# A change to a kernel

A Trainium2 kernel in raw Bass. Each change is traced through the code before it is run; then its result is given, and at the end why.

## The inputs

From the reference program:

~~~python
D_MODEL = 1024
BATCH = 1
SEQ = 512
DEPTH = 1
HEAD_DIM = 64
DIL_GROUPS = ((128, 1), (512, 4), (2048, 16))
DIL_HEADS_PER_GROUP = 4
N_DIL_HEADS = DIL_HEADS_PER_GROUP * len(DIL_GROUPS)
N_SB_HEADS = 8
DIL_WIDTH = N_DIL_HEADS * HEAD_DIM
DIL_OUT_WIDTH = DIL_HEADS_PER_GROUP * HEAD_DIM
SB_WIDTH = N_SB_HEADS * HEAD_DIM
D_FF = 4 * D_MODEL
BLOCK = 128
RMS_EPS = 1e-6
NEG_INF = -1e30
IN_COLS = 3 * DIL_WIDTH + 3 * SB_WIDTH + 2 * D_MODEL
SPLITS = (DIL_WIDTH, 2 * DIL_WIDTH, 3 * DIL_WIDTH,
          3 * DIL_WIDTH + SB_WIDTH, 3 * DIL_WIDTH + 2 * SB_WIDTH, 3 * DIL_WIDTH + 3 * SB_WIDTH,
          3 * DIL_WIDTH + 3 * SB_WIDTH + D_MODEL)
CHUNK = 64
N_META = 16
EPS = 1e-6
POOL_WIDTH = 512
POOL_GROUPS = 4
POOL_GROUP_DIM = POOL_WIDTH // POOL_GROUPS
POOL_WINDOWS = (2, 4, 8, 16)
GLA_HEADS = 4
GLA_DK = 64
GLA_DV = 128
GLA_KEY = GLA_HEADS * GLA_DK
GLA_VAL = GLA_HEADS * GLA_DV
GLA_GATE_RANK = 16
GLA_TAU = 16.0
D_FF_2 = 4 * D_MODEL
def setup_inputs(seed=0):
    out = dict(first_inputs(seed))
    for name, value in second_inputs(seed + 1).items():
        if name != "x":
            out[name + "_2"] = value
    return out
def setup_inputs(seed=0):
    import zlib
    import numpy as np
    out = dict(_drawn_inputs(seed))
    spreads = {}
    factors = {'norm_mix_g': 4.122,
     'b_gate': 8.0,
     'b_gate_2': 3.797,
     'gla_norm_2': 4.107,
     'norm_mlp_g': 4.287}
    for name, (base, spread) in spreads.items():
        noise = np.random.default_rng([zlib.crc32(name.encode()), seed]).standard_normal(out[name].shape)
        drawn = base * np.exp(spread * noise) if base else spread * noise
        out[name] = __import__('jax').numpy.asarray(drawn.astype(out[name].dtype))
    for name, factor in factors.items():
        out[name] = (out[name] * factor).astype(out[name].dtype)
    return out
~~~

## The kernel

This version passes the check below. Parts that the changes do not touch are left out, as marked.

~~~python
from contextlib import ExitStack
import concourse.bass as bass
from concourse import mybir
F32 = mybir.dt.float32
F32R = mybir.dt.float32r
I32 = mybir.dt.int32
BF16 = mybir.dt.bfloat16
U32 = mybir.dt.uint32
ALU = mybir.AluOpType
ACT = mybir.ActivationFunctionType
AX_X = mybir.AxisListType.X
P = 128
DM = 1024
KT = DM // P
S1 = 512
# ... lines 16 to 21 left out
D_FF = 4 * DM
CHUNKS = D_FF // DM
NEG = -1.0e30
EPS = 1.0e-6
HB = 256
B11, T1, T2_, T3, T4, B21, B22 = range(7)
# ... lines 28 to 55 left out
def make_loads():
# ... lines 57 to 68 left out
    wide("w_in", 3 * DIL_W + 3 * SB_W + DM, 8)
# ... lines 70 to 74 left out
    for c in range(CHUNKS):
        wide("mlp_in", c * DM, 8)
# ... lines 77 to 89 left out
    wide("w_in_2", 2064 + DM, 8)
# ... lines 91 to 94 left out
    for c in range(CHUNKS):
        wide("mlp_in_2", c * DM, 8)
# ... lines 97 to 129 left out
def build(nc, d):
# ... lines 131 to 133 left out
    for p, (_, _, kt, n, t) in enumerate(loads):
        for i in range(n):
            slab[t + i] = (p, i, kt, n)
    def weight_view(name, at, kt, cols):
        if name == "pool_mix":
            return d["w_pool_mix_2"][0].rearrange("g c e -> c g e")
        if name in ("mlp_out", "mlp_out_2"):
            c, i = at
            w = d["w_mlp_out" if name == "mlp_out" else "w_ff2_2"][0]
            return w[c * DM:(c + 1) * DM, i * 256:(i + 1) * 256].rearrange("(k p) n -> p k n", p=P)
# ... lines 144 to 148 left out
    with ctx:
        def sb(name, shape, dt=F32):
            return ctx.enter_context(nc.sbuf_tensor(name, shape, dt))
        def sem(name):
            return ctx.enter_context(nc.semaphore(name))
# ... lines 154 to 156 left out
        raw = sb("raw", [P, 2, 2 * DM])
        wh, wl = sb("wh", [P, 2, DM], F32R), sb("wl", [P, 2, DM], F32R)
# ... lines 159 to 171 left out
        with nc.sbuf_tensor("arena", [P, AR], F32) as arena:
            pass
        with ExitStack() as inner:
            Hl = inner.enter_context(nc.sbuf_tensor("Hl", [P, 4, 7 * HB], F32R))
            Sh = inner.enter_context(nc.sbuf_tensor("Sh", [P, 3 * S1], F32R))
            Sl = inner.enter_context(nc.sbuf_tensor("Sl", [P, 3 * S1], F32R))
            zf = inner.enter_context(nc.sbuf_tensor("zf", [P, 2048 + 3072 + 2304 + 1280], F32))
        W2h, W2l = sb("W2h", [P, KT, DM], F32R), sb("W2l", [P, KT, DM], F32R)
        late = sb("late", [P, 3 * DM])
        ps = ctx.enter_context(nc.psum_tensor("ps", [P, 8, 512], F32))
# ... lines 182 to 204 left out
        Vs = [SQ[:, :, :].rearrange("p a b -> p (a b)")[:, 0:DM].rearrange("p (c x) -> p c x", c=4),
              F[:, :, :].rearrange("p a b -> p (a b)")[:, 0:DM].rearrange("p (c x) -> p c x", c=4)]
# ... lines 207 to 241 left out
        raw2, g_row = late[:, 0:2 * DM], late[:, 2 * DM:3 * DM]
# ... lines 243 to 250 left out
        w_landed = [sem("w_landed0"), sem("w_landed1")]
# ... lines 252 to 255 left out
        hi_ready, lo_ready = sem("hi_ready"), sem("lo_ready")
        slab_done, evac_done = sem("slab_done"), sem("evac_done")
# ... lines 258 to 287 left out
            sem("gu_psum"), sem("u_ready"), sem("u_abs"), sem("u_exp"), sem("u_ln"), sem("la_ready"),
            sem("bs_ready"), sem("ebe_ready"))
        vr_psum, vr_copied = sem("vr_psum"), sem("vr_copied")
        d_ready, d_abs, d_exp, qk_ready, mm_done, sc_done = (
            sem("d_ready"), sem("d_abs"), sem("d_exp"), sem("qk_ready"), sem("mm_done"), sem("sc_done"))
        kn_psum, kn_copied, kv_psum, st_done = sem("kn_psum"), sem("kn_copied"), sem("kv_psum"), sem("st_done")
        o_step, o_sq, o_ms, o_sqrt, o_rstd, o_copied, o_turned = (
            sem("o_step"), sem("o_sq"), sem("o_ms"), sem("o_sqrt"), sem("o_rstd"), sem("o_copied"),
            sem("o_turned"))
        win_done = sem("win_done")
# ... lines 298 to 305 stand in the diff
            sem("hid_sq"), sem("t_diff"), sem("t4_diff"), sem("hid_hi"), sem("hid_lo"))
        w2_landed, w2_slot, w2_hi, w2_lo, g_landed = (
            sem("w2_landed"), sem("w2_slot"), sem("w2_hi"), sem("w2_lo"), sem("g_landed"))
        y_sq, y_low, y_eps_ready, y_ms, y_sqrt, y_rstd = (
            sem("y_sq"), sem("y_low"), sem("y_eps_ready"), sem("y_ms"), sem("y_sqrt"), sem("y_rstd"))
        y_left, y_right, out_done = sem("y_left"), sem("y_right"), sem("out_done")
        def dense_psum(t, kind):
            if kind == ONE:
                return ps[:, t % 2, :]
            bank = 2 * ((t + 1) % 2)
# ... lines 316 to 324 left out
            return ap.rearrange("p (a b) -> p a b", a=2) if kind == ALL else ap
        def flat(bank):
            return ps[:, bank:bank + 2, :].rearrange("p a b -> p (a b)")
        def width(kind):
            return S2 if kind == ALL else S1
        def raw_half(p_slot, half, kt, n):
            return raw[:, p_slot, 0:kt * n * P].rearrange("p (k n) -> p k n", k=kt)[
                :, :, half * P:(half + 1) * P]
        T_TOK = T2_MLP + 16 * (CHUNKS - 1) + 8
        W2_AT = {2: (0,), 3: (1,), 5: (2,), 6: (3, 4), 7: (5,)}
# ... lines 335 to 348 stand in the diff
            buf = AA if which == ONE else BB
            return buf[:, :, :, :].rearrange("p a k n -> p (a k n)")[:, 0:4 * 7 * HB].rearrange("p (k n) -> p k n", k=4)
        def hidden_part(t, k, b, n=1):
            return t[:, k, b * HB:(b + n) * HB]
        def so_far(which, per_chunk):
            return per_chunk * (CHUNKS - 1) if which == REAL else 0
        def quarter(p, o, kappa):
            return raw[:, p % 2, :].rearrange("p (k n) -> p k n", k=KT)[:, 4 * kappa:4 * kappa + 4, o * P:(o + 1) * P]
        def lower_pair(p):
# ... lines 358 to 360 left out
        def blk(ap):
            return ap.rearrange("p (k n) -> p k n", k=4)
        def pair_banks(q):
            base = 4 * (q % 2)
            return base + 2, base, base + 3, base + 1
# ... lines 366 to 379 left out
        def lr_slab(col):
            return w_slab(wh, T2_LR % 2, KT)[:, :, col:col + 16]
# ... lines 382 to 419 left out
        MLPS = {ONE: (T_MLP, N_HID, first_mlp), REAL: (T2_MLP, N2_HID, second_mlp)}
        block = ctx.enter_context(nc.Block())
        @block.sync
        def _(sp):
# ... lines 424 to 445 left out
            def mlp_loads(which, w1, w2):
                t0, _, p0 = MLPS[which]
                with sp.Fori(0, CHUNKS - 1) as c:
                    for i in range(8):
                        sp.wait_ge(lo_ready, t0 + 16 * c + 2 * i - 2)
                        if i < 4:
                            src = w1[:, bass.ds(c * DM + i * 256, 256)]
                        else:
                            src = w2[bass.ds(c * DM, DM), (i - 4) * 256:(i - 3) * 256]
# ... lines 455 to 477 left out
            def load_w2(i, landed):
                w2 = d["w_ff2_2"][0][(CHUNKS - 1) * DM:CHUNKS * DM, i * 256:(i + 1) * 256]
# ... lines 480 to 484 left out
            sp.dma_start(g_row, d["norm_final_2"].rearrange("(o n) -> o n", o=1).to_broadcast([P, DM]))\
# ... lines 486 to 500 left out
        def _(pool):
# ... lines 502 to 511 left out
            def convert_first(q, done):
                pool.wait_ge(w_first[q], 16)
                pool.tensor_copy(first_weights(wh, q), first_raw(q)).then_inc(done, 1)
# ... lines 515 to 540 left out
            def strassen_sums(which):
                t0, _, p0 = MLPS[which]
                pool.memset(mids, 0.0).then_inc(mids_zero, 1)
# ... lines 544 to 551 left out
                pool.tensor_tensor(x[:, :, 0, 1], x[:, :, 0, 1], mids[:, :, 0:HB], ALU.add).then_inc(x_combined, 1)
                pool.tensor_tensor(x[:, :, 1, 0], x[:, :, 1, 0], mids[:, :, 0:HB], ALU.subtract).then_inc(x_combined, 1)
                pool.tensor_tensor(x[:, :, 1, 1], x[:, :, 1, 1], mids[:, :, 0:HB], ALU.subtract).then_inc(x_combined, 1)
                pool.wait_ge(x_combined, n + 3)
                pool.tensor_tensor(x[:, :, 1, 1], x[:, :, 1, 1], mids[:, :, HB:2 * HB], ALU.subtract).then_inc(x_combined, 1)
                pool.wait_ge(x_combined, n + 4)
            def s13_sums(which, c, q):
                w = d["w_mlp_out" if which == ONE else "w_ff2_2"][0]
                u = so_far(which, 4) + 4 * c + q
                S3, S1_ = third(q), first(q)
                rows, cols = w[c * DM:(c + 1) * DM, :], slice(q * 256, (q + 1) * 256)
                right = slice(q * 256 + P, (q + 1) * 256)
# ... lines 564 to 570 stand in the diff
                pool.wait_ge(s13_base, 32 * u + 32)
                for kappa, s in ((0, S3), (1, S1_)):
                    pool.dma_start(blk(sums[:, s]), rows[kappa * S1:(kappa + 1) * S1, right]
                                   .rearrange("(k p) n -> p k n", p=P), accum_op=ALU.add).then_inc(s13_sum[q % 2], 16)
            after(pool.memset(masks[:, :, :], 1.0))
            for i, b in enumerate((32, 16, 8, 4, 2, 1)):
                for h in range(2):
                    v = masks[64 * h:64 * h + 64, i, :].rearrange("p (a b) -> p a b", b=b)
                    after(pool.affine_select(out=v, in_=v, compare_op=ALU.is_ge, fill=0.0, base=0,
                                             pattern=[[-b, CH // b], [0, b]], channel_multiplier=1))
# ... lines 581 to 618 left out
            done = 0
            for g in range(4):
# ... lines 621 to 626 left out
                for k in range(g + 1):
# ... lines 628 to 632 left out
                    done += 1
                    pool.wait_ge(win_done, done)
# ... lines 635 to 638 left out
        def _(act):
            act.dma_start(grow[0:KT, :], d["norm_mix_g"][0].rearrange("(a b) -> a b", b=P)).then_inc(gain_in, 16)
            def convert(t):
# ... lines 642 to 646 left out
                if t >= 2:
                    act.wait_ge(slab_done, t - 1)
                if t == T2_LR:
                    act.activation(lr_slab(0), raw_slab(t)[:, :, 0:16], ACT.Copy).then_inc(hi_ready, 1)
                else:
                    act.activation(w_slab(wh, t % 2, kt), raw_slab(t), ACT.Copy).then_inc(hi_ready, 1)
            def split(n, dst, src):
                act.wait_ge(f_ready, staged(n))
                act.activation(dst, src, ACT.Copy).then_inc(hi_split, 1)
# ... lines 656 to 661 left out
            def feed(norm, n, m, col, kind, dst=None, ready=None):
                if ready is not None:
                    ready()
                if m == KT - 1:
                    square(norm, m, kind)
                act.activation((Ah if dst is None else dst)[:, m, 0:width(kind)], X[:, m, S2 - width(kind):S2],
                               ACT.Copy, scale=vecT[:, col + m:col + m + 1]).then_inc(hi_split, 1)
# ... lines 669 to 677 left out
            def strassen_chunk(which, c):
                t0, _, p0 = MLPS[which]
                Hh, t = hidden_high(which), t0 + 16 * c
                squares, diffs, fourths = (so_far(which, n) + n * c for n in (8, 8, 4))
                pairs, blocks = so_far(which, 4) + 4 * c, so_far(which, 24) + 24 * c
                def slab_weights(j):
                    i = j // 2
                    if j % 2 == 0:
                        act.wait_ge(w_landed[(p0 + i) % 2], landed_count(p0, i) + 64 * c)
                    act.activation(w_slab(wh, j % 2, KT), raw_half((p0 + i) % 2, j % 2, KT, 2), ACT.Copy)\
                       .then_inc(hi_ready, 1)
# ... lines 689 to 703 stand in the diff
                    k = j % 4
                    f = first_half(k)[:, 0:3:2] if j < 4 else second_half[:, 3:5]
                    if j < 6:
                        act.wait_ge(slab_done, t + j + 1)
# ... lines 708 to 713 stand in the diff
                    if j < 4:
                        act.activation(hidden_part(Hh, k, B11, 2), first_half(k)[:, 0:2].rearrange("p b n -> p (b n)"),
                                       ACT.Copy).then_inc(hid_hi, 1)
# ... lines 717 to 731 stand in the diff
                for q in range(4):
                    done = blocks + 6 * q
# ... lines 734 to 749 stand in the diff
                        act.activation(w_slab(wh, 1, KT), raw_half(p0 % 2, 1, KT, 2), ACT.Copy).then_inc(hi_ready, 1)
            def mlp_last():
                t0, n0, w = T_MLP + 16 * (CHUNKS - 1), N_HID, width(ONE)
                for j in range(16):
                    t = t0 + j
                    if j < 7:
                        convert(t + 2)
                    if j < 8:
                        split(n0 + j, Ah[:, j, 0:w], F[:, (n0 + j) % 2, 0:w])
                    else:
# ... lines 760 to 769 left out
                        act.activation(Bh[:, m, META:S2], x, ACT.Copy, scale=gain2[:, m:m + 1])\
                           .then_inc(hi_split, 1)
                        if m == 0:
                            act.activation(Bh[:, :, 0:META], meta2, ACT.Copy).then_inc(meta_hi, 1)
# ... lines 774 to 782 left out
            def w2_high(i):
# ... lines 784 to 787 left out
                act.activation(w2_slab(W2h, i), raw2_half(i), ACT.Copy).then_inc(w2_hi, 1)
            def mlp_tokens():
                for j in range(8):
# ... lines 791 to 794 left out
                    act.activation(Bh[:, j, 0:S1], F[:, (N2_HID + j) % 2, 0:S1], ACT.Copy).then_inc(hi_split, 1)
                    for i in W2_AT.get(j, ()):
                        w2_high(i)
                for g in range(8):
                    a, t = g % 4, T_TOK + g
                    act.wait_ge(slab_done, t + 1)
# ... lines 801 to 806 left out
                    if g >= 4:
# ... lines 808 to 811 left out
                        act.activation(out_tile(a)[:, 0:S1], out_tile(a)[:, 0:S1], ACT.Copy, scale=r).then_inc(y_left, 1)
            act.preload_act_table(ACT.Sqrt)
            act.wait_ge(gain_ready, 1)
            def x_copy(m):
                act.wait_ge(act_ready, N_MIX + m + 1)
                act.activation(X[:, m, META:S2], ps[:, X_BANKS[m % 6], :], ACT.Copy).then_inc(xt_copied_act, 1)
            def x_hi(m):
                act.wait_ge(xt_psum, m + 1)
                act.activation(Ah[:, m, 0:S1], ps[:, X_BANKS[m % 6], :], ACT.Copy,
# ... lines 821 to 834 left out
            for a in range(4):
# ... lines 836 to 841 left out
                act.activation(SQ[:, :, :].rearrange("p a b -> p (a b)")[:, 0:DM], xnat[:, a, :], ACT.Square,
# ... lines 843 to 845 left out
            def v_copy(i, dst):
                act.wait_ge(vtrans_done, i + 1)
                act.activation(dst, ps[:, 6 + i % 2, :].rearrange("p (a b) -> p a b", a=4), ACT.Copy)\
                   .then_inc(vnat_copied, 1)
            for t in range(T_QKV_A + 3, T_GATE_A):
                convert(t + 1)
                if t == T_QKV_A + 9:
                    act.wait_ge(vec_ready, 1)
                    act.activation(halfb[:, :], vecT[:, B_GATE:B_GATE + 16], ACT.Copy, scale=0.5)\
# ... lines 855 to 861 left out
            def dil_exp(u):
                _, jp, _, w, c1 = dil_unit(u)
# ... lines 864 to 870 left out
            def dil_copy(u):
                n, _, _, _, c1 = dil_unit(u)
# ... lines 873 to 876 left out
                act.activation(PT[:, :, 0:ncol], ps[:, 4:6, 0:ncol], ACT.Copy).then_inc(pt_copied, 1)
            def dil_scale(u):
                _, jp, _, w, c1 = dil_unit(u)
                ncol = c1 + 2 * w
                act.wait_ge(rden_done, u + 1)
                for b in range(2):
                    x = 2 * u + b
                    act.activation(Lg[u % 2][:, b, 0:ncol], Lg[u % 2][:, b, 0:ncol], ACT.Copy,
                                   scale=stat[:, 3, x:x + 1]).then_inc(p_norm, 1)
            def oa_hi_copy(k):
                act.wait_ge(pv_done, 2 * k + 2)
                act.activation(oa_view(Bh, 3 - k), oT_view(k), ACT.Copy).then_inc(oa_hi, 1)
# ... lines 889 to 918 left out
            def sb_copy(w):
# ... lines 920 to 923 left out
                act.activation(PTb[:, :, 0:nk], ps[:, 4:6, 0:nk], ACT.Copy).then_inc(sb_pt_copied, 1)
            def ob_hi_copy(k):
                n = 3 - k
                act.wait_ge(sb_pv, 4 * k + 4)
                act.activation(Bh[:, 2:6, n * P:(n + 1) * P],
                               ps[:, ob_bank(n), :].rearrange("p (a b) -> p a b", a=4), ACT.Copy).then_inc(ob_hi, 1)
# ... lines 930 to 971 left out
            def job(what):
# ... lines 973 to 975 left out
                elif kind == "v_rows":
                    h = what[1]
                    act.wait_ge(vr_psum, h + 1)
                    act.activation(Vn[:, 0:4, h * P:(h + 1) * P],
                                   ps[:, 6 + h % 2, :].rearrange("p (m d) -> p m d", m=4), ACT.Copy)\
                       .then_inc(vr_copied, 1)
                    if h == 3:
                        act.wait_ge(vr_psum, 5)
                        act.activation(Vn[0:CH, 4, :], ps[0:CH, 6, :], ACT.Copy).then_inc(vr_copied, 1)
# ... lines 985 to 999 left out
                elif kind == "unit_mm":
                    y = what[1]
                    if U_END <= y < U_START:
                        j = y - U_END
                        act.wait_ge(kn_psum, j + 1)
                        act.activation(Kn[:, j, :], ps[:, 6 + j, :], ACT.Copy).then_inc(kn_copied, 1)
# ... lines 1006 to 1027 left out
            def evac(t):
# ... lines 1029 to 1042 left out
                elif T2_GO <= t < T2_OUT:
                    n = N2_M + t - T2_GO
                    if t == T2_GO:
                        act.wait_ge(slab_done, T2_GO)
# ... lines 1047 to 1066 left out
        def _(dve):
            def convert(t):
# ... lines 1069 to 1072 left out
                if t == T2_LR:
                    dve.tensor_tensor(lr_slab(16), raw_slab(t)[:, :, 0:16], lr_slab(0), ALU.subtract)\
                       .then_inc(lo_ready, 1)
                else:
                    dve.tensor_tensor(w_slab(wl, t % 2, kt), raw_slab(t), w_slab(wh, t % 2, kt), ALU.subtract)\
                       .then_inc(lo_ready, 1)
            def split(n, lo, src, hi):
                dve.wait_ge(hi_split, n + 1)
                dve.tensor_tensor(lo, src, hi, ALU.subtract).then_inc(act_ready, 1)
# ... lines 1082 to 1087 left out
            def feed(norm, n, m, col, kind, hi=None, lo=None):
# ... lines 1089 to 1093 left out
                dve.scalar_tensor_tensor(out=lo[:, m, 0:w], in0=X[:, m, S2 - w:S2], scalar=vecT[:, col + m:col + m + 1],
                                         in1=hi[:, m, 0:w], op0=ALU.mult, op1=ALU.subtract).then_inc(act_ready, 1)
            def stats(norm):
                dve.wait_ge(stat_done, norm + 1)
                dve.tensor_scalar(RS[:, 0:S1], ps[:, 7, :], 1.0 / DM, EPS, ALU.mult, ALU.add).then_inc(ms_ready, 1)
# ... lines 1099 to 1101 left out
            def scaled(t, dst, kind, rows=P):
                scale = RS[0:rows, META:S2] if kind == REAL else RS[0:rows, 0:width(kind)]
                dve.wait_ge(slab_done, t + 1)
                dve.tensor_tensor(tokens(dst, kind), dense_psum(t, kind)[0:rows], tokens(scale, kind), ALU.mult)\
                   .then_inc(evac_done, 1)
            def gated(t, no, g, dst, kind):
                dve.wait_ge(slab_done, t + 1)
# ... lines 1109 to 1111 left out
            def add_half(t, m, kind):
                dve.wait_ge(slab_done, t + 1)
# ... lines 1114 to 1116 left out
            def add_residual(t, ps_t, m, kind):
                dve.wait_ge(slab_done, t + 1)
                dve.tensor_tensor(X[:, m, META:S2], X[:, m, META:S2], dense_psum(ps_t, kind), ALU.add)\
                   .then_inc(evac_done, 1)
            def strassen_chunk(which, c):
                t0, _, p0 = MLPS[which]
                Hh, t = hidden_high(which), t0 + 16 * c
                squares, parts = so_far(which, 8) + 8 * c, so_far(which, 12) + 12 * c
                pairs, blocks = so_far(which, 4) + 4 * c, so_far(which, 24) + 24 * c
                reads = so_far(which, 8) + 8 * c
                def slab_weights(p, slot, count):
                    dve.wait_ge(hi_ready, count)
                    dve.tensor_tensor(w_slab(wl, slot, KT), raw_half(p % 2, slot, KT, 2), w_slab(wh, slot, KT),
                                      ALU.subtract).then_inc(lo_ready, 1)
# ... lines 1131 to 1137 stand in the diff
                def fourth_sum(q):
                    if q > 0:
                        dve.wait_ge(s4_lo, pairs + q)
                    dve.wait_ge(s2_sum, pairs + q + 1)
                    dve.tensor_tensor(blk(sums[:, S4]), quarter(p0 + 4 + q, 0, 1), blk(sums[:, S2_]), ALU.add)                       .then_inc(s4_sum, 1)
                def upper_left(q):
# ... lines 1144 to 1165 stand in the diff
                    dve.wait_ge(slab_done, t + j + 1)
                    if 0 < j < 4:
                        dve.wait_ge(hid_lo, parts + j)
                    if j >= 5:
                        dve.wait_ge(hid_lo, parts + 4 + 2 * k)
                    dve.scalar_tensor_tensor(out=f, in0=halves(dense_psum(t0 + j, which)), scalar=0.0,
                                             in1=halves(RS[:, 0:S1]), op0=ALU.max, op1=ALU.mult).then_inc(evac_done, 1)
                    if j < 6:
                        slab_weights(p0 + (j + 2) // 2, j % 2, t + j + 3)
# ... lines 1175 to 1187 stand in the diff
                    else:
                        h = second_half
                        dve.scalar_tensor_tensor(out=h[:, 0], in0=h[:, 4], scalar=-1.0, in1=first_half(k)[:, 1],
                                                 op0=ALU.mult, op1=ALU.subtract)
                        dve.tensor_tensor(h[:, 1], h[:, 4], first_half(k)[:, 2], ALU.subtract).then_inc(t_diff, 1)
                        dve.wait_ge(t_diff, squares + j + 1)
                        dve.scalar_tensor_tensor(out=h[:, 2], in0=h[:, 0], scalar=-1.0, in1=h[:, 3],
                                                 op0=ALU.mult, op1=ALU.subtract).then_inc(t4_diff, 1)
                        if j == 6:
                            upper_left(0)
# ... lines 1198 to 1210 stand in the diff
                    g1, g2, g3, g4 = pair_banks(q)
# ... lines 1212 to 1219 stand in the diff
                    dve.wait_ge(blk_done, done + 4)
                    dve.wait_ge(mid_read, reads + 2 * q + 1)
                    dve.tensor_tensor(mid, mid, ps[:, g2:g4 + 1, 0:HB], ALU.add).then_inc(mid_read, 1)
                    if last:
# ... lines 1224 to 1235 stand in the diff
                        slab_weights(p0, 1, t + 18)
                    else:
                        lower(q + 1)
            def mlp_last():
                t0, n0, w = T_MLP + 16 * (CHUNKS - 1), N_HID, width(ONE)
                for j in range(16):
                    t = t0 + j
                    if j < 7:
                        convert(t + 2)
                    if j < 8:
                        f = F[:, (n0 + j) % 2, 0:w]
                        dve.wait_ge(slab_done, t + 1)
# ... lines 1248 to 1252 left out
                    else:
# ... lines 1254 to 1265 left out
                        dve.scalar_tensor_tensor(out=Bl[:, m, META:S2], in0=X[:, m, META:S2],
                                                 scalar=gain2[:, m:m + 1], in1=Bh[:, m, META:S2],
                                                 op0=ALU.mult, op1=ALU.subtract).then_inc(act_ready, 1)
                        if m == 0:
                            dve.wait_ge(meta_hi, 1)
                            dve.tensor_tensor(Bl[:, :, 0:META], meta2, Bh[:, :, 0:META], ALU.subtract)\
# ... lines 1272 to 1282 left out
            def w2_low(i):
# ... lines 1284 to 1286 left out
                dve.tensor_tensor(w2_slab(W2l, i), raw2_half(i), w2_slab(W2h, i), ALU.subtract).then_inc(w2_lo, 1)
            def mlp_tokens():
                for j in range(8):
# ... lines 1290 to 1293 left out
                    dve.wait_ge(slab_done, t + 1)
# ... lines 1295 to 1299 left out
                    dve.tensor_tensor(Bl[:, j, 0:S1], f, Bh[:, j, 0:S1], ALU.subtract).then_inc(act_ready, 1)
# ... lines 1301 to 1303 left out
                for g in range(8):
                    a, t = g % 4, T_TOK + g
                    if g < 4:
# ... lines 1307 to 1309 left out
                        dve.tensor_scalar(y_eps[:, a:a + 1], y_sum[:, a:a + 1], 1.0 / DM, EPS, ALU.mult, ALU.add)\
# ... lines 1311 to 1313 left out
                    else:
# ... lines 1315 to 1317 left out
                        dve.tensor_scalar(r, y_sum[:, g:g + 1], 1.0 / DM, y_eps[:, a:a + 1], ALU.mult, ALU.add)\
# ... lines 1319 to 1322 left out
                        dve.scalar_tensor_tensor(out=out_tile(a)[:, S1:DM], in0=dense_psum(t, REAL), scalar=r,
                                                 in1=g_row[:, S1:DM], op0=ALU.mult, op1=ALU.mult).then_inc(y_right, 1)
# ... lines 1325 to 1359 left out
            def x_lo(m):
                dve.wait_ge(hi_split, N_MIX + m + 1)
                dve.scalar_tensor_tensor(out=Al[:, m, 0:S1], in0=ps[:, X_BANKS[m % 6], :],
                                         scalar=vecT[:, G_MIX + m:G_MIX + m + 1], in1=Ah[:, m, 0:S1],
                                         op0=ALU.mult, op1=ALU.subtract).then_inc(act_ready, 1)
            def convert_first(q, landed, n, done):
                dve.wait_ge(landed, n)
                dve.tensor_tensor(first_weights(wl, q), first_raw(q), first_weights(wh, q), ALU.subtract)\
                   .then_inc(done, 1)
# ... lines 1369 to 1393 left out
            for t in (0, 1):
                dve.wait_ge(slab_done, t + 1)
# ... lines 1396 to 1398 left out
            dve.tensor_scalar(r_x, stat[:, 4, 4:8], 1.0 / DM, EPS, ALU.mult, ALU.add).then_inc(ms_ready, 1)
# ... lines 1400 to 1411 left out
            for t in range(T_QKV_A + 3, T_GATE_A + 1):
                dve.wait_ge(slab_done, t)
# ... lines 1414 to 1443 left out
            def oa_lo(k):
                dve.wait_ge(oa_hi, k + 1)
                dve.tensor_tensor(oa_view(Bl, 3 - k), oT_view(k), oa_view(Bh, 3 - k), ALU.subtract)\
# ... lines 1447 to 1484 left out
            def ob_lo(k):
                n = 3 - k
                dve.wait_ge(ob_hi, k + 1)
                dve.tensor_tensor(Bl[:, 2:6, n * P:(n + 1) * P],
                                  ps[:, ob_bank(n), :].rearrange("p (a b) -> p a b", a=4),
                                  Bh[:, 2:6, n * P:(n + 1) * P], ALU.subtract).then_inc(ob_ready, 1)
# ... lines 1491 to 1527 left out
            def first_stats():
                dve.wait_ge(stat_done, 3)
                dve.tensor_scalar(RS1, ps[:, 7, :], 1.0 / DM, EPS, ALU.mult, ALU.add).then_inc(ms1_step, 1)
# ... lines 1531 to 1533 left out
                dve.scalar_tensor_tensor(out=RS[:, META:S2], in0=ps[:, 6, :], scalar=1.0 / DM, in1=RS[:, META:S2],
                                         op0=ALU.mult, op1=ALU.add)
                dve.tensor_scalar(RS[:, 0:META], ps[:, 5, 0:META], 1.0 / DM, EPS, ALU.mult, ALU.add)\
# ... lines 1537 to 1555 left out
            def evac(t):
# ... lines 1557 to 1560 left out
                elif t < T2_A:
                    dve.wait_ge(slab_done, t + 1)
# ... lines 1563 to 1571 left out
                elif t == T2_PM:
                    dve.wait_ge(slab_done, t + 1)
# ... lines 1574 to 1609 left out
            def job(what):
# ... lines 1611 to 1616 left out
                elif kind == "decay":
                    for j in range(2):
                        dve.wait_ge(u_ln, j + 1)
                        dve.scalar_tensor_tensor(out=la[:, j, PAD:PADL], in0=UU[:, j, :], scalar=0.0, in1=E2,
                                                 op0=ALU.min, op1=ALU.subtract).then_inc(la_ready, 1)
# ... lines 1622 to 1625 left out
                elif kind == "unit_d":
# ... lines 1627 to 1633 left out
                    dve.tensor_tensor(Ed[:, x % 2, :].rearrange("p (a b) -> p a b", b=b), v, ref, ALU.subtract)\
# ... lines 1635 to 1718 left out
                elif kind == "pool_split":
# ... lines 1720 to 1724 left out
                    dve.scalar_tensor_tensor(out=f, in0=wsum[:, g % 2, META:S2], scalar=1.0 / w,
                                             in1=apad[:, g, META:], op0=ALU.mult, op1=ALU.subtract)\
# ... lines 1727 to 1762 left out
        def _(pe):
            def products(t_ps, slot, kt, Oh, Ol, o0, kind, k_from, k_to, ready=None, col0=0):
                h, l = w_slab(wh, slot, kt), w_slab(wl, slot, kt)
                last = None
                for k in range(k_from, k_to):
                    if ready is not None:
                        ready(k)
# ... lines 1770 to 1784 left out
            def full_slab(t, Oh, Ol, o0, kind, ready=None, col0=0):
                kt = slab[t][2]
                slab_start(t)
                products(t, t % 2, kt, Oh, Ol, o0, kind, 0, kt, ready, col0).then_inc(slab_done, 1)
# ... lines 1789 to 1795 left out
                pe.matmul(ps[:, 7, :], ones[:, :], SS[:, 0:S1], start=True, stop=True).then_inc(stat_done, 1)
            def slab_with_stats(t, ops, kind, ready, sums):
                slab_start(t)
                products(t, t % 2, KT, *ops, 0, kind, 0, KT // 2, ready)
                sums()
                products(t, t % 2, KT, *ops, 0, kind, KT // 2, KT, ready).then_inc(slab_done, 1)
            def strassen_chunk(which, c):
                t0, t = MLPS[which][0], MLPS[which][0] + 16 * c
                Hh = hidden_high(which)
                pairs, parts = so_far(which, 4) + 4 * c, so_far(which, 12) + 12 * c
# ... lines 1806 to 1813 stand in the diff
                            ready(k)
                        for i, (w, x) in enumerate(((a[0], Hh), (a[0], Hl), (a[1], Hh))):
                            mm = pe.matmul(ps[:, bank, 0:HB], w[:, k, :], hidden_part(x, k, b),
                                           start=(first and k == 0 and i == 0), stop=(k == 3 and i == 2),
                                           skip_group_check=True)
                    return mm
                for j in range(1, 8):
                    pe.wait_ge(lo_ready, t + j + 1)
                    pe.wait_ge(evac_done, t + j - 1)
                    products(t0 + j, j % 2, KT, *NORMED[which], 0, which, 0, KT).then_inc(slab_done, 1)
                for q in range(4):
                    g1, g2, g3, g4 = pair_banks(q)
                    pe.wait_ge(a11_lo, pairs + q + 1)
                    if q == 0:
                        pe.wait_ge(hid_lo, parts + 4)
                        pe.wait_ge(evac_done, t + 7)
# ... lines 1830 to 1850 stand in the diff
                    block_product(A22_, T4, g4, False).then_inc(slab_done, 2)
                pe.wait_ge(lo_ready, t + 17)
                pe.wait_ge(evac_done, t + 14)
                products(t0, 0, KT, *NORMED[which], 0, which, 0, KT).then_inc(slab_done, 1)
            def mlp_last():
                t0 = T_MLP + 16 * (CHUNKS - 1)
                for j in range(1, 16):
                    ops = HIDDEN[ONE] if j >= 8 else NORMED[ONE]
                    full_slab(t0 + j, *ops, 0, ONE, split_ready(N_HID) if j == 8 else None)
            def mlp_tokens():
# ... lines 1861 to 1864 left out
                for g in range(8):
# ... lines 1866 to 1879 left out
                    mm.then_inc(slab_done, 1)
# ... lines 1881 to 1909 left out
            def warm(n):
                for _ in range(n):
# ... lines 1912 to 1916 left out
            def first_product(t, k, w, x, first=False, last=False):
                return pe.matmul(dense_psum(t, ONE), w_slab(w, t, KT)[:, k, :], x[:, k, 0:S1], start=first, stop=last)
            def first_hh(k):
# ... lines 1920 to 1924 left out
                for t in range(2):
                    first_product(t, k, wh, Ah, first=(k == 0))
            def first_lh(k):
                pe.wait_ge(act_ready, N_MIX + k + 1)
                for t in range(2):
                    first_product(t, k, wh, Al)
            def first_hl(k):
# ... lines 1932 to 1935 left out
                for t in range(2):
                    first_product(t, k, wl, Ah)
# ... lines 1938 to 1958 left out
            for t in range(2):
                for k in range(4, KT):
# ... lines 1961 to 1963 left out
                    first_product(t, k, wh, Ah)
                    first_product(t, k, wh, Al)
                    mm = first_product(t, k, wl, Ah, last=(k == KT - 1))
                mm.then_inc(slab_done, 1)
# ... lines 1968 to 2110 left out
            for i in range(SB_STEPS):
                if i < 16:
# ... lines 2113 to 2116 left out
                    if i % 2:
                        mm.then_inc(slab_done, 1)
# ... lines 2119 to 2248 left out
            for t in range(T2, T2_OUT):
                if t == T2_PM:
                    slab_start(t)
                    pe.wait_ge(vr_copied, 5)
                    h, l = w_slab(wh, t % 2, 4), w_slab(wl, t % 2, 4)
# ... lines 2254 to 2257 left out
                    mm.then_inc(slab_done, 1)
# ... lines 2259 to 2262 left out
                elif t == T2_LR:
                    slab_start(t)
                    for k in range(KT):
                        for b in (Bh, Bl):
                            for half in range(2):
                                mm = pe.matmul(dense_psum(t, ALL)[:, half, :], w_slab(wh, t % 2, KT)[:, k, :],
                                               b[:, k, half * HALF2:(half + 1) * HALF2],
                                               start=k == 0 and b is Bh, stop=k == KT - 1 and b is Bl)
                    mm.then_inc(slab_done, 1)
# ... lines 2272 to 2285 left out
def kernel(**inputs):
# ... lines 2287 to 2295 left out
    aps["out"] = nc.dram_tensor("out_0", (1, S1, DM), F32, kind="ExternalOutput").ap()
# ... lines 2297 to 2299 left out
~~~

## The check

Each version is built for the chip and then run in the instruction-level simulator with its race detector on. The run must end, and the outputs must be finite and agree with the reference within bounds. A version can fail by a data race, a semaphore race, a deadlock, NaN or inf, wrong values, a read of memory that it has not written, or a refusal by the build. The simulator fills memory that was never written with NaN and refuses most reads of bytes that still belong to an earlier tile. The race detector takes semaphore waits and drains, with what follows from them, as order. Queue order serves between TensorE's matmuls and transposes, except in the row-tile case below; on another engine it does not order a compute instruction's write after an earlier compute instruction's read, whatever the distance. It also counts as data races, when nothing orders them, two engines on one PSUM bank and 32-partition quadrant, reads included; two matmuls from different row tiles of one tiling mode into one bank and quadrant; and two Pool instructions in which different Q7 cores both read or both write the same 16 partitions, the cores being counted from each operand's start partition. A wait on an engine's compute instruction covers its earlier compute instructions. Most reads of SBUF or PSUM bytes last written under another tensor's name are refused, padding included.

## Change 1, to the kernel above

~~~diff
--- before.py
+++ after.py
@@ -298,8 +298,8 @@
         silu_tanh, silu_done = sem("silu_tanh"), sem("silu_done")
         blk_done, mid_read, mids_zero, x_combined = (
             sem("blk_done"), sem("mid_read"), sem("mids_zero"), sem("x_combined"))
-        a11_hi, a11_lo, s1_hi, s1_lo = sem("a11_hi"), sem("a11_lo"), sem("s1_hi"), sem("s1_lo")
-        s23_hi, s23_lo, s4_hi, s4_lo = sem("s23_hi"), sem("s23_lo"), sem("s4_hi"), sem("s4_lo")
+        a11_hi, a11_lo, s13_hi, s13_lo = sem("a11_hi"), sem("a11_lo"), sem("s13_hi"), sem("s13_lo")
+        s2_hi, s2_lo, s4_hi, s4_lo = sem("s2_hi"), sem("s2_lo"), sem("s4_hi"), sem("s4_lo")
         s13_base, s2_sum, s4_sum = sem("s13_base"), sem("s2_sum"), sem("s4_sum")
         s13_sum = sem("s13_sum0"), sem("s13_sum1")
         hid_sq, t_diff, t4_diff, hid_hi, hid_lo = (
@@ -335,14 +335,14 @@
         W2_AT_OUT = {1: 6, 2: 7}
         mids = zf[:, 0:2048].rearrange("p (q n) -> p q n", q=4)
         sums = zf[:, 2048:5120].rearrange("p (s n) -> p s n", s=6)
-        S2_, S4 = 4, 5
+        S4, S2_ = 4, 5
         second_half = zf[:, 7424:8704].rearrange("p (b n) -> p b n", b=5)
         def third(q):
             return 2 * (q % 2)
         def first(q):
             return 2 * (q % 2) + 1
-        def third_and_second(q):
-            return sums[:, third(q):S2_ + 1:S2_ - third(q)]
+        def first_and_third(q):
+            return sums[:, third(q):first(q) + 1].rearrange("p s n -> p (s n)")
         def first_half(k):
             return zf[:, 5120 + (3 - k) * 512:5120 + (3 - k) * 512 + 768].rearrange("p (b n) -> p b n", b=3)
         def hidden_high(which):
@@ -564,7 +564,7 @@
                 if c == 0 and q == 0:
                     pool.wait_ge(slab_done, MLPS[which][0] + 1)
                 if u > 1:
-                    pool.wait_ge(s23_lo, u - 1)
+                    pool.wait_ge(s4_lo, u - 1)
                 for o, s in ((0, S3), (1, S1_)):
                     at = slice(q * 256 + o * P, q * 256 + o * P + P)
                     pool.dma_start(blk(sums[:, s]), rows[0:S1, at].rearrange("(k p) n -> p k n", p=P))                        .then_inc(s13_base, 16)
@@ -689,15 +689,19 @@
                 def upper_left(q):
                     act.wait_ge(w_landed[(p0 + 4 + q) % 2], landed_count(p0, 4 + q) + 64 * c)
                     act.activation(blk(Sh[:, 0:S1]), quarter(p0 + 4 + q, 0, 0), ACT.Copy).then_inc(a11_hi, 1)
-                def first_sum(q):
+                def first_sums(q):
                     act.wait_ge(s13_sum[q % 2], 16 * pairs + 32 * (q // 2) + 32)
-                    act.activation(Sh[:, S1:2 * S1], sums[:, first(q)], ACT.Copy).then_inc(s1_hi, 1)
-                def middle_sums(q):
+                    act.activation(Sh[:, S1:3 * S1], first_and_third(q), ACT.Copy).then_inc(s13_hi, 1)
+                def second_sum(q):
                     act.wait_ge(s2_sum, pairs + q + 1)
-                    act.activation(wh[:, 0, :].rearrange("p (s n) -> p s n", s=2), third_and_second(q), ACT.Copy)                       .then_inc(s23_hi, 1)
+                    act.activation(wh[:, 0, S1:DM], sums[:, S2_], ACT.Copy).then_inc(s2_hi, 1)
                 def fourth_sum(q):
                     act.wait_ge(s4_sum, pairs + q + 1)
-                    act.activation(Sh[:, 2 * S1:3 * S1], sums[:, S4], ACT.Copy).then_inc(s4_hi, 1)
+                    act.activation(wh[:, 0, 0:S1], sums[:, S4], ACT.Copy).then_inc(s4_hi, 1)
+                def last_sums(q):
+                    act.wait_ge(s4_sum, pairs + q + 1)
+                    act.activation(wh[:, 0, :], sums[:, S4:S2_ + 1].rearrange("p s n -> p (s n)"), ACT.Copy)\
+                       .then_inc(s4_hi, 1)
                 def lower(q):
                     act.activation(lower_slot(wh), lower_pair(p0 + 4 + q), ACT.Copy).then_inc(hi_ready, 2)
                 for j in range(8):
@@ -708,6 +712,9 @@
                         slab_weights(j + 2)
                     if j == 5:
                         upper_left(0)
+                    if j == 7:
+                        act.wait_ge(slab_done, t + 7)
+                        second_sum(0)
                     act.wait_ge(evac_done, t + j + 1)
                     act.activation(f, f, ACT.Square).then_inc(hid_sq, 1)
                     act.wait_ge(t_diff, diffs + j + 1)
@@ -717,15 +724,13 @@
                     else:
                         act.activation(hidden_part(Hh, k, T2_, 2), second_half[:, 0:2].rearrange("p b n -> p (b n)"),
                                        ACT.Copy).then_inc(hid_hi, 1)
-                        if j == 6:
+                        if j == 7:
                             fourth_sum(0)
                         act.wait_ge(t4_diff, fourths + k + 1)
                         act.activation(hidden_part(Hh, k, T4, 3), second_half[:, 2:5].rearrange("p b n -> p (b n)"),
                                        ACT.Copy).then_inc(hid_hi, 1)
                     if j == 2:
-                        first_sum(0)
-                    if j == 6:
-                        middle_sums(0)
+                        first_sums(0)
                     if j == 7:
                         act.wait_ge(slab_done, t + j + 1)
                         lower(0)
@@ -734,16 +739,14 @@
                     if q < 3:
                         act.wait_ge(blk_done, done + 1)
                         upper_left(q + 1)
-                        act.wait_ge(blk_done, done + 2)
-                        first_sum(q + 1)
                         act.wait_ge(blk_done, done + 4)
-                        middle_sums(q + 1)
+                        first_sums(q + 1)
                         act.wait_ge(blk_done, done + 5)
-                        fourth_sum(q + 1)
+                        last_sums(q + 1)
                         act.wait_ge(slab_done, t + 8 + 2 * q + 2)
                         lower(q + 1)
                     else:
-                        act.wait_ge(blk_done, done + 4)
+                        act.wait_ge(blk_done, done + 5)
                         act.wait_ge(w_landed[p0 % 2], landed_count(p0, 8) + 64 * c)
                         act.activation(w_slab(wh, 0, KT), raw_half(p0 % 2, 0, KT, 2), ACT.Copy).then_inc(hi_ready, 1)
                         act.wait_ge(slab_done, t + 16)
@@ -1131,7 +1134,7 @@
                 def second_sum(q):
                     p = p0 + 4 + q
                     if q > 0:
-                        dve.wait_ge(s23_lo, pairs + q)
+                        dve.wait_ge(s4_lo, pairs + q)
                     dve.wait_ge(w_landed[p % 2], landed_count(p0, 4 + q) + 64 * c)
                     dve.wait_ge(s13_sum[q % 2], 16 * pairs + 32 * (q // 2) + 32)
                     dve.tensor_tensor(blk(sums[:, S2_]), blk(sums[:, first(q)]), quarter(p, 0, 0), ALU.add)                       .then_inc(s2_sum, 1)
@@ -1144,22 +1147,31 @@
                     dve.wait_ge(a11_hi, pairs + q + 1)
                     dve.tensor_tensor(blk(Sl[:, 0:S1]), quarter(p0 + 4 + q, 0, 0), blk(Sh[:, 0:S1]),
                                       ALU.subtract).then_inc(a11_lo, 1)
-                def first_sum(q):
-                    dve.wait_ge(s1_hi, pairs + q + 1)
-                    dve.tensor_tensor(Sl[:, S1:2 * S1], sums[:, first(q)], Sh[:, S1:2 * S1], ALU.subtract).then_inc(s1_lo, 1)
-                def middle_sums(q):
-                    dve.wait_ge(s23_hi, pairs + q + 1)
-                    dve.tensor_tensor(wl[:, 0, :].rearrange("p (s n) -> p s n", s=2), third_and_second(q),
-                                      wh[:, 0, :].rearrange("p (s n) -> p s n", s=2), ALU.subtract).then_inc(s23_lo, 1)
+                def first_sums(q):
+                    dve.wait_ge(s13_hi, pairs + q + 1)
+                    dve.tensor_tensor(Sl[:, S1:3 * S1], first_and_third(q), Sh[:, S1:3 * S1], ALU.subtract)\
+                       .then_inc(s13_lo, 1)
+                def second_low(q):
+                    dve.wait_ge(s2_hi, so_far(which, 1) + c + 1)
+                    dve.tensor_tensor(wl[:, 0, S1:DM], sums[:, S2_], wh[:, 0, S1:DM], ALU.subtract).then_inc(s2_lo, 1)
                 def fourth_low(q):
                     dve.wait_ge(s4_hi, pairs + q + 1)
-                    dve.tensor_tensor(Sl[:, 2 * S1:3 * S1], sums[:, S4], Sh[:, 2 * S1:3 * S1], ALU.subtract)                       .then_inc(s4_lo, 1)
+                    dve.tensor_tensor(wl[:, 0, 0:S1], sums[:, S4], wh[:, 0, 0:S1], ALU.subtract).then_inc(s4_lo, 1)
+                def last_low(q):
+                    dve.wait_ge(s4_hi, pairs + q + 1)
+                    dve.tensor_tensor(wl[:, 0, :], sums[:, S4:S2_ + 1].rearrange("p s n -> p (s n)"), wh[:, 0, :],
+                                      ALU.subtract).then_inc(s4_lo, 1)
                 def lower(q):
                     dve.wait_ge(hi_ready, t + 8 + 2 * q + 2)
                     dve.tensor_tensor(lower_slot(wl), lower_pair(p0 + 4 + q), lower_slot(wh), ALU.subtract)\
                        .then_inc(lo_ready, 2)
                 def halves(ap):
                     return ap.rearrange("p (t n) -> p t n", t=2)
+                def first_mids(q):
+                    g1, _, g3, _ = pair_banks(q)
+                    dve.wait_ge(blk_done, blocks + 6 * q + 2)
+                    dve.tensor_tensor(halves(mids[:, q]), halves(mids[:, q]), ps[:, g1:g3 + 1, 0:HB], ALU.add)\
+                       .then_inc(mid_read, 1)
                 for j in range(8):
                     k = j % 4
                     f = first_half(k)[:, 0:3:2] if j < 4 else second_half[:, 3:5]
@@ -1175,13 +1187,13 @@
                     if j == 6:
                         fourth_sum(0)
                     if j == 7:
-                        middle_sums(0)
+                        second_low(0)
                     dve.wait_ge(hid_sq, squares + j + 1)
                     if j < 4:
                         h = first_half(k)
                         dve.tensor_tensor(h[:, 1], h[:, 0], h[:, 2], ALU.subtract).then_inc(t_diff, 1)
                         if j == 3:
-                            first_sum(0)
+                            first_sums(0)
                         dve.wait_ge(hid_hi, parts + j + 1)
                         dve.tensor_tensor(hidden_part(Hl, k, B11, 2), h[:, 0:2].rearrange("p b n -> p (b n)"),
                                           hidden_part(Hh, k, B11, 2), ALU.subtract).then_inc(hid_lo, 1)
@@ -1198,13 +1210,14 @@
                         dve.wait_ge(hid_hi, parts + 4 + 2 * k + 1)
                         dve.tensor_tensor(hidden_part(Hl, k, T2_, 2), h[:, 0:2].rearrange("p b n -> p (b n)"),
                                           hidden_part(Hh, k, T2_, 2), ALU.subtract).then_inc(hid_lo, 1)
+                        if j == 7:
+                            fourth_low(0)
+                            first_mids(0)
                         dve.wait_ge(hid_hi, parts + 4 + 2 * k + 2)
                         dve.tensor_tensor(hidden_part(Hl, k, T4, 3), h[:, 2:5].rearrange("p b n -> p (b n)"),
                                           hidden_part(Hh, k, T4, 3), ALU.subtract).then_inc(hid_lo, 1)
                     if j == 5:
                         second_sum(0)
-                    if j == 6:
-                        fourth_low(0)
                     if j == 7:
                         lower(0)
                 for q in range(4):
@@ -1212,8 +1225,8 @@
                     done, last = blocks + 6 * q, q == 3
                     x0, x1 = X[:, 2 * q, META:S2], X[:, 2 * q + 1, META:META + HB]
                     mid = halves(mids[:, q])
-                    dve.wait_ge(blk_done, done + 2)
-                    dve.tensor_tensor(mid, mid, ps[:, g1:g3 + 1, 0:HB], ALU.add).then_inc(mid_read, 1)
+                    if q > 0:
+                        first_mids(q)
                     if not last:
                         second_sum(q + 1)
                         fourth_sum(q + 1)
@@ -1224,12 +1237,11 @@
                         slab_weights(p0, 0, t + 17)
                     else:
                         upper_left(q + 1)
-                        first_sum(q + 1)
-                        middle_sums(q + 1)
+                        first_sums(q + 1)
                     dve.wait_ge(blk_done, done + 6)
                     dve.tensor_tensor(halves(x0), halves(x0), ps[:, g1:g3 + 1, 0:HB], ALU.add)
                     if not last:
-                        fourth_low(q + 1)
+                        last_low(q + 1)
                     dve.wait_ge(slab_done, t + 8 + 2 * q + 2)
                     dve.tensor_tensor(x1, x1, ps[:, g4, 0:HB], ALU.subtract).then_inc(evac_done, 2)
                     if last:
@@ -1806,8 +1818,8 @@
                 reads = so_far(which, 8) + 8 * c
                 upper, lower = slice(0, S1), slice(S1, DM)
                 A12_, A22_ = (blk(wh[:, 1, upper]), blk(wl[:, 1, upper])), (blk(wh[:, 1, lower]), blk(wl[:, 1, lower]))
-                S3_, S2_ = (blk(wh[:, 0, upper]), blk(wl[:, 0, upper])), (blk(wh[:, 0, lower]), blk(wl[:, 0, lower]))
-                A11_, S1_, S4_ = ((blk(Sh[:, i * S1:(i + 1) * S1]), blk(Sl[:, i * S1:(i + 1) * S1])) for i in range(3))
+                S4_, S2_ = (blk(wh[:, 0, upper]), blk(wl[:, 0, upper])), (blk(wh[:, 0, lower]), blk(wl[:, 0, lower]))
+                A11_, S3_, S1_ = ((blk(Sh[:, i * S1:(i + 1) * S1]), blk(Sl[:, i * S1:(i + 1) * S1])) for i in range(3))
                 def block_product(a, b, bank, first, ready=None):
                     for k in range(4):
                         if ready is not None:
@@ -1830,21 +1842,23 @@
                     else:
                         pe.wait_ge(evac_done, t + 8 + (2 * (q - 1) if q >= 2 else 0))
                     block_product(A11_, B11, g1, True).then_inc(blk_done, 1)
-                    pe.wait_ge(s1_lo, pairs + q + 1)
+                    pe.wait_ge(s13_lo, pairs + q + 1)
                     block_product(S1_, T1, g3, True).then_inc(blk_done, 1)
-                    pe.wait_ge(s23_lo, pairs + q + 1)
-                    ready = None
+                    ready, all_ready = None, None
                     if q == 0:
+                        pe.wait_ge(s2_lo, so_far(which, 1) + c + 1)
                         pe.wait_ge(evac_done, t + 8)
                         def ready(k):
                             pe.wait_ge(hid_lo, parts + 4 + 2 * k + 1)
+                        def all_ready(k):
+                            pe.wait_ge(hid_lo, parts + 4 + 2 * k + 2)
+                    else:
+                        pe.wait_ge(s4_lo, pairs + q + 1)
                     block_product(S2_, T2_, g2, True, ready).then_inc(blk_done, 1)
                     block_product(S3_, T3, g4, True).then_inc(blk_done, 1)
-                    if q == 0:
-                        pe.wait_ge(hid_lo, parts + 12)
                     pe.wait_ge(s4_lo, pairs + q + 1)
                     pe.wait_ge(mid_read, reads + 2 * q + 1)
-                    block_product(S4_, B22, g3, False).then_inc(blk_done, 1)
+                    block_product(S4_, B22, g3, False, all_ready).then_inc(blk_done, 1)
                     pe.wait_ge(lo_ready, t + 8 + 2 * q + 2)
                     block_product(A12_, B21, g1, False).then_inc(blk_done, 1)
                     pe.wait_ge(mid_read, reads + 2 * q + 2)
~~~

### Trace

1. Hunks in order.
- Semaphores: `s1_*` and `s23_*` become `s13_*` and `s2_*`; the number stays eight.
- `S4, S2_ = 4, 5` swaps two slots of `sums`; `first_and_third(q)` covers slots 0:2 or 2:4.
- Pool: the refill of `sums` for u > 1 now waits on `s4_lo`.
- ScalarE helpers: S3 and S1 go to `Sh[:, S1:3*S1]`; S4 and S2 go to `wh[:, 0, :]`, in two pieces for q = 0.
- ScalarE j loop: `second_sum(0)` and `fourth_sum(0)` at j = 7, `first_sums(0)` at j = 2.
- ScalarE q loop: waits at block counts 1, 4, 5; the last pair waits for `done + 5`.
- VectorE: `second_sum` waits `s4_lo`; new low parts; `first_mids(0)` moves into j = 7; `last_low(q + 1)` follows the `x0` add.
- TensorE: `S4_, S2_` in slot 0 of `wh`/`wl`; `A11_, S3_, S1_` in `Sh`/`Sl`; waits changed, `all_ready` added.

2. Do writer and reader agree on layout? `third(q)` is 0 or 2 and `first(q)` is 1 or 3, so the copied 1024 columns hold S3 then S1. TensorE unpacks `A11_, S3_, S1_` for i = 0, 1, 2, which matches. `sums[:, S4:S2_ + 1]` is slots 4:6, so S4 lands in `wh[:, 0, 0:S1]` and S2 in the other half. TensorE takes `S4_` from `upper` and `S2_` from `lower`. The q = 0 pieces write the same halves. All views are contiguous and 512 or 1024 wide on both sides.

3. Counts. Per chunk `s13_hi`, `s13_lo`, `s4_hi` and `s4_lo` each rise by 4, which fits `pairs = 4c`, or 12 + 4c in the second MLP. `s2_hi` and `s2_lo` rise once per chunk and are awaited at `so_far(which, 1) + c + 1`: 1, 2, 3 and then 4, 5, 6. `mid_read` still rises 8 per chunk: `first_mids(q)` gives reads + 2q + 1, the later add gives reads + 2q + 2. Each of these semaphores has one incrementing engine, so no wait can be met by a different increment.

4. May ScalarE overwrite slot 0 of `wh` at j = 7? The previous occupant is slab 6. The new `act.wait_ge(slab_done, t + 7)` covers slabs 0 to 6, including the TensorE reads of `wl` slot 0. VectorE's earlier read of `wh` slot 0 came before `lo_ready`, which TensorE awaited. `second_low(0)` writes `wl[:, 0, S1:DM]` after `s2_hi`, and `fourth_low(0)` writes the other half after `s4_hi`; both inherit that order. Slab 7 is in slot 1, untouched until `lower(0)`, which waits t + 8.

5. `Sh` at j = 2 is written 1024 wide instead of 512. In chunk 1 the old S3 and S1 were read by TensorE at q = 3 of chunk 0, before slab 0 of chunk 1, and ScalarE has seen `slab_done` past that. VectorE's `first_sums(0)` at j = 3 waits `s13_hi`. In the first chunk the last third of `Sh` and `Sl` is first written a few slabs sooner than before, over old arena bytes. The mixer lines are left out. What is printed shows slab waits t + 1 to t + 3 ahead of it, on a product of the normalised residual. First writes precede the first TensorE read through `s13_lo`.

6. Does the hoisted `first_mids(0)` make a cycle? VectorE stops there for `blk_done >= blocks + 2`. TensorE needs `a11_lo` (VectorE, j = 6), `hid_lo` parts + 4, `evac_done` t + 7 and `s13_lo` (VectorE, j = 3), all issued earlier. The A11 and S1 products use banks 2 and 3 and the `B11`, `T1` parts, complete after j = 3. So both end. Before it, `fourth_low(0)` waits `s4_hi`: ScalarE's `fourth_sum(0)` sits after the `T2_` copy and needs only `s4_sum` from VectorE j = 6, and that copy needs the `t_diff` that VectorE has already given. `second_low(0)` needs `s2_hi`, which needs slab 6 and the `s2_sum` of j = 5. No cycle.

7. Banks around `first_mids(0)`. VectorE reads `ps[:, 2:4, 0:HB]`. TensorE goes on to S2 in bank 0 and S3 in bank 1, both after `evac_done, t + 8`. The next write to bank 3 is the S4 product, behind `mid_read, reads + 2 * q + 1`, and bank 2 follows it in queue order. The Trainium skill makes a shared bank and quadrant across engines a collision, reads included; this wait keeps the two apart.

8. `mids` across updates. The second add waits `mid_read, reads + 2 * q + 1`, so it sees the first. In the next chunk the first add follows the second through TensorE's wait for reads + 2q + 2, then `slab_done`. The `mids_zero` wait is not in the chunk's printed q loop, so moving the add skips no printed wait; its own line is left out.

9. Hidden parts for q = 0. The S2 and S3 products use `T2_`, `T3`: `ready(k)` waits parts + 5, 7, 9, 11. `B22` is in the second copy of each k: `all_ready` waits parts + 6, 8, 10, 12. The A12 product with `B21` and the A22 product with `T4` come later, so parts + 12 still precedes them. VectorE reaches parts + 12 after `first_mids(0)`, and S2 and S3 do not need it. For q > 0 no waits are needed, as everything is in place.

10. Middle trip, q = 1. ScalarE: `done + 1` frees A11; `done + 4` means S1 (block 2) and S3 (block 4) are read, so `Sh[:, S1:3*S1]` is free; `done + 5` means S2 and S4 are read, so `wh` slot 0 is free. VectorE: `first_mids(1)`, `second_sum(2)`, `fourth_sum(2)`, second mid add, `upper_left(2)`, `first_sums(2)`, block 6, `x0`, `last_low(2)`. TensorE reaches block 6 of q = 1 on values given before: `s4_lo` pairs + 2, both `mid_read`s, and `lower(1)`. Then `last_low(2)` gets `s4_hi` after block 5. TensorE's S2 of q = 2 waits `s4_lo` pairs + 3. This runs.

11. Overwriting `sums[S2_]` and `sums[S4]`. `second_sum(1)` waits `s4_lo` pairs + 1, from `fourth_low(0)`. That instruction follows `second_low(0)` on the same engine, and a wait covers earlier instructions; the ScalarE reads are inside through `s2_hi` and `s4_hi`. For q = 0 of the next chunk there is no direct wait, but `last_low(3)` precedes TensorE's S2, then `slab_done`, which VectorE has awaited by j = 5.

12. Pool refill. u = 2 waits `s4_lo` 1, u = 4 waits 3 and u = 12 waits 11: the low part of pair u − 2. It is behind `first_sums` and `second_sum` of that pair on VectorE, and the ScalarE copy through `s13_hi`. Is it too late? u = 2 is used in q = 1 and released at j = 7. u = 4 is released during q = 1, for use in the next chunk. No cycle. A pair's two accumulates both land at full counts of 32.

13. Last trip, q = 3. S4 now lives in `wh` slot 0, so the next slab must wait for block 5, and the line says `done + 5`. VectorE's `slab_weights(p0, 0, t + 17)` waits `hi_ready`; block 5 needs only `s4_lo`, the first `mid_read` and finished hidden parts. Raw slots are still last read by `lower(q)`, whose place is unchanged, so loads keyed to `lo_ready` keep their cover.

14. Weighing. No fault was found. The riskiest access is the S4 and S2 pair in slot 0 of `wh`, shared with dense slabs; `act.wait_ge(slab_done, t + 7)`, `act.wait_ge(blk_done, done + 5)` and `pe.wait_ge(s4_lo, pairs + q + 1)` close it. Next is `first_mids(0)` inside j = 7, closed by step 6. The residue is the unseen arena use before the first MLP chunk. The forecast is a pass.

Verdict before the run: it passes the check (chance of passing: 88 in 100).

### Result

The version passed the check. It also gave the right result on a Trainium2 chip.

## Why change 1 passed

A near version failed with a data race:

~~~text
RaceCondition: Single-core race (core 0)
WRITE(wh) without proper synchronization with prior op READ(wh) which is PE instruction #2572, but this WRITE is only synchronized with PE instructions through #2570.
Prior Instruction I-7411 :  PE Matmult out=[dt.float32@ps_set+3584:[[4096, 128], [1, 256]]] in=[dt.float32r@Hl_set+1536:[[7168, 128], [1, 256]], dt.float32r@wh_set:[[2048, 128], [1, 128]]] start_tensor_calc=False stop_tensor_calc=False tile_size=(128, 128) tile_position=(0, 0) 
[cut]
~~~

From that version to this one:

~~~diff
--- before.py
+++ after.py
@@ -747,5 +747,5 @@
                         lower(q + 1)
                     else:
-                        act.wait_ge(blk_done, done + 4)
+                        act.wait_ge(blk_done, done + 5)
                         act.wait_ge(w_landed[p0 % 2], landed_count(p0, 8) + 64 * c)
                         act.activation(w_slab(wh, 0, KT), raw_half(p0 % 2, 0, KT, 2), ACT.Copy).then_inc(hi_ready, 1)
~~~

The place most easily broken is slot 0 of `wh` at q = 3. Change 1 moves S4 out of `Sh` into `wh[:, 0, 0:S1]`, beside S2. TensorE's order is A11, S1, S2, S3, S4, A12, so S4 is block 5. ScalarE then overwrites the whole slot with `act.activation(w_slab(wh, 0, KT), raw_half(p0 % 2, 0, KT, 2), ACT.Copy)`. The line that keeps it right is `act.wait_ge(blk_done, done + 5)`.

The near version has `done + 4` there, which covers S3 but not S4. Its message fits that pair. `ps_set+3584` is 7 × 512, bank 7, which is g3 for q = 3 (`pair_banks` gives 6, 4, 7, 5). `Hl_set+1536` is 6 × 256, block `B22` at k = 0. The `wh` operand starts at 0, the S4 half. So the unordered read is the second matmul of `block_product(S4_, B22, g3, False, all_ready)`. The message names the write only as `WRITE(wh)`; the diff makes it this copy.

In the kernel before the change `done + 4` sufficed: slot 0 held S3 and S2, blocks 4 and 3, and S4 lay in `Sh`. The deciding rule comes from the message and the stated check: a write needs a wait covering the other engine's earlier reads.

The trace in hindsight. The forecast was right. Step 13 decided it: S4 now sits in slot 0 of `wh`, "so the next slab must wait for block 5", and the printed line does. Step 14 ranked that line among those that close the riskiest access.

One phrase is false. Step 10 says TensorE reaches block 6 on "both `mid_read`s"; block 6 is A12 into g1, and `pe.wait_ge(mid_read, reads + 2 * q + 2)` comes after it, so only the first, reads + 2q + 1, is needed. The conclusion stands.

Step 5 (earlier arena use) and step 8 (the `mids_zero` wait) rested partly on left-out lines; the pass settles both for the simulator, and the correct chip run reported no wrong result.

To carry over. When a change moves an operand into a buffer that another engine refills, recount which product reads it last and check that the refill's semaphore value covers that product, in the last trip as well as the middle ones.
